# A change to a kernel

A Trainium2 kernel in raw Bass. Each change is traced through the code before it is run; then its result is given, and at the end why.

## The inputs

From the reference program:

~~~python
D_MODEL = 1024
BATCH = 1
SEQ = 256
DEPTH = 2
GRID_W = 64
CTX_LEN = 256
EPS = 1e-6
ROPE_BASE = 10000.0
F32 = jnp.float32
ML_HEADS = 4
ML_QK = 128
ML_V = 256
ML_CHUNK = 64
ML_QKW = ML_HEADS * ML_QK
ML_W = ML_HEADS * ML_V
SSD_HEADS = 16
SSD_P = 64
SSD_N = 64
SSD_GROUPS = 2
SSD_HPG = SSD_HEADS // SSD_GROUPS
SSD_CONV = 5
SSD_CHUNK = 64
SSD_W = SSD_HEADS * SSD_P
SSD_GN = SSD_GROUPS * SSD_N
SSD_XBC = SSD_W + 2 * SSD_GN
MLA_HEADS = 8
MLA_NOPE = 64
MLA_ROPE = 32
MLA_V = 64
MLA_Q_RANK = 384
MLA_KV_RANK = 256
MLA_SCALE = (MLA_NOPE + MLA_ROPE) ** -0.5
Q_BLOCK = 128
RW_HEADS = 16
RW_N = 64
RW_DECAY_RANK = 64
RW_A_RANK = 64
RW_GATE_RANK = 128
RW_W = RW_HEADS * RW_N
N_EXPERTS = 16
N_GROUPS = 4
EXPERTS_PER_GROUP = N_EXPERTS // N_GROUPS
TOP_K = 2
EXPERT_FF = 512
AB_SPLITS = (ML_QKW, ML_QKW, ML_W, ML_W, 2 * ML_HEADS, 2 * ML_HEADS, SSD_W, SSD_XBC, 2 * SSD_HEADS)
AB_IN = sum(AB_SPLITS)
AB_OUT = ML_W + SSD_W
MLA_IN = sum(MLA_SPLITS)
RW_IN = sum(RW_SPLITS)
~~~

The reference program's inputs, by name, type and shape:

~~~text
x: float32 [1, 256, 1024]
c: float32 [1, 1024]
ctx: float32 [1, 256, 1024]
c_ctx: float32 [1024]
w_mod: float32 [2, 1024, 6144]
b_mod: float32 [2, 6144]
norm_g: float32 [2, 4, 1024]
ab_w_in: float32 [1, 1024, 5424]
ab_w_out: float32 [1, 2048, 1024]
ml_i_bias: float32 [1, 2, 4]
ml_f_bias: float32 [1, 2, 4]
ml_norm: float32 [1, 1024]
ssd_conv_w: float32 [1, 5, 1280]
ssd_conv_b: float32 [1, 1280]
ssd_dt_bias: float32 [1, 2, 16]
ssd_a_log: float32 [1, 2, 16]
ssd_d: float32 [1, 16]
ssd_norm: float32 [1, 1024]
cd_w_in: float32 [1, 1024, 4128]
cd_w_out: float32 [1, 1536, 1024]
mla_qn: float32 [1, 384]
mla_w_uq: float32 [1, 384, 768]
mla_kvn: float32 [1, 256]
mla_w_ukv: float32 [1, 256, 1024]
rw_mu: float32 [1, 3456]
rw_w0: float32 [1, 2, 1024]
rw_w2: float32 [1, 2, 64, 1024]
rw_a0: float32 [1, 2, 1024]
rw_a2: float32 [1, 2, 64, 1024]
rw_g2: float32 [1, 128, 1024]
rw_kk: float32 [1, 1024]
rw_ka: float32 [1, 1024]
rw_rk: float32 [1, 16, 64]
rw_ln: float32 [1, 1024]
router_w: float32 [1024, 16]
router_bias: float32 [16]
exp_w_gate: float32 [2, 16, 1024, 512]
exp_w_up: float32 [2, 16, 1024, 512]
exp_w_down: float32 [2, 16, 512, 1024]
sh_w_gate: float32 [2, 1024, 512]
sh_w_up: float32 [2, 1024, 512]
sh_w_down: float32 [2, 512, 1024]
~~~

## The kernel

This version passes the check below. Parts that the changes do not touch are left out, as marked.

~~~python
from contextlib import ExitStack
import numpy as np
import concourse.bass as bass
from concourse import mybir
F32 = mybir.dt.float32
F32R = mybir.dt.float32r
ALU = mybir.AluOpType
ACT = mybir.ActivationFunctionType
AX = mybir.AxisListType
P = 128
D = 1024
KD = D // P
NC_, NL = 256, 256
T = NC_ + NL
# ... lines 15 to 19 left out
AH, NOPE, ROPE, AV = 8, 64, 32, 64
HD = NOPE + ROPE
# ... lines 22 to 24 left out
L = 64
# ... lines 26 to 43 left out
NVT = -(-NVEC // P)
# ... lines 45 to 48 left out
def constants():
# ... lines 50 to 59 left out
    for st, inc in (((s < t), (s <= t)), ((s > t), (s >= t))):
# ... lines 61 to 68 left out
    one = np.ones((P, 2, 8, L), np.float32)
# ... lines 70 to 72 left out
    rows = NL // 64
# ... lines 74 to 82 left out
        self.known, self.new, self.block = known, {}, 0
# ... lines 84 to 89 left out
    def tick(self, *labels):
        self.n += 1
        for label in map(self.steps.name, labels):
            self.steps.new[label] = [self.name, self.n]
        return 1
# ... lines 95 to 98 left out
    def wait_ge(self, sem, value):
        if sem is not None and self.waited.get(id(sem), 0) < value:
            self.waited[id(sem)] = value
            self.e.wait_ge(sem, value)
def program(nc, A, out, known):
    steps = Steps(known)
    with ExitStack() as ctx:
        def sb(name, shape):
            return ctx.enter_context(nc.sbuf_tensor(name, shape, F32))
        def semaphore(name):
            return ctx.enter_context(nc.semaphore(name))
        pe_done, act_done = semaphore("tensor_steps_done"), semaphore("scalar_steps_done")
        dve_done, pool_done = semaphore("vector_steps_done"), semaphore("gpsimd_steps_done")
        done = {"pe": pe_done, "act": act_done, "dve": dve_done, "pool": pool_done}
        pe, act, dve, pool = (Engine(n, s, steps) for n, s in done.items())
        sp = Engine("sp", None, steps)
        def at(label):
            name, value = steps.known.get(steps.name(label), (None, 0))
            return done.get(name), value
# ... lines 118 to 138 left out
        scratch = sb("scratch", [P, T])
# ... lines 140 to 144 left out
        with nc.sbuf_tensor("arena", [P, 35000], F32) as arena:
            pass
        ctx.enter_context(nc.sbuf_tensor("arena_for_experts", [P, PARTS], F32))
        parts = ctx.enter_context(nc.sbuf_tensor("parts", [P, 35000 - PARTS], F32R))
        banks = ctx.enter_context(nc.psum_tensor("banks", [P, 8, 512], F32))
        ps = [banks[:, i, :] for i in range(8)]
# ... lines 151 to 194 left out
        for n_, c_ in (("r", C_R), ("rk", C_RK), ("rv", C_RV)):
# ... lines 196 to 209 left out
        def stream_weights(last):
            while issued[0] <= min(last + NSLOT, len(pieces) - 1):
# ... lines 212 to 214 left out
                src, kt, n = pieces[i]
# ... lines 216 to 262 left out
        def mms(o, pairs, first=True, last=True):
# ... lines 264 to 276 left out
        def load_all():
            xin = region(0, TT, D)
            rows = region(4096, NVT, P)
            def sp_():
# ... lines 281 to 285 left out
                flat = {"norm_g": "l a (r p) -> (l a r) p", "b_mod": "l (r p) -> (l r) p", "c": "l (r p) -> (l r) p",
                        "c_ctx": "(r p) -> r p", "ssd_conv_w": "l a (r p) -> (l a r) p", "rw_w0": "l a (r p) -> (l a r) p",
                        "rw_a0": "l a (r p) -> (l a r) p", "rw_rk": "l (r q) n -> (l r) (q n)"}
                for n_, k_ in VEC_PARTS:
                    pat = flat.get(n_, "l (r p) -> (l r) p")
                    kw = {"q": 2} if n_ == "rw_rk" else {"p": P}
                    src = A[n_].rearrange(pat, **kw)
                    a0 = VEC[n_]
# ... lines 294 to 374 left out
        def modulation():
            rows = region(30000, 4, 512)
# ... lines 377 to 412 left out
        def rms_block(tag, src, n, cols, dim, use, sq_at, pool_=None, beside=None, sp_=None):
# ... lines 414 to 551 left out
        def scans(src, dst_f, dst_b, op, first):
            n = src[0].shape[0]
            unit = (ones if op == ALU.add else zeros)[0:n, 0:1]
            how = (ALU.mult, ALU.add) if op == ALU.add else (ALU.add, ALU.max)
# ... lines 556 to 801 left out
        def mlstm_out():
            sq = a_e.rearrange("p a b c -> p (a b) c")
            inv = a_q
            beside = Beside([0, 1, 2, 3, 4, 5], 4, [(0, 24, mod[:, 0:24])])
# ... lines 806 to 828 left out
        def ssd_prepare():
# ... lines 830 to 846 left out
            def read(e, copy, j):
                e.wait_ge(*at(("xt", j)))
                if j < 8:
                    tt, half = divmod(j, 2)
# ... lines 851 to 863 left out
        def ssd():
# ... lines 865 to 869 left out
            def pe_():
# ... lines 871 to 881 left out
                for it in range(n):
                    hd, d, p, hf = head(it)
                    if it + 2 < n:
                        expo(it + 2)
                    if hf == 0 and d == 0 and p >= 2:
                        pe.wait_ge(*at(("y read", p - 2)))
                    o = ps[4 + p % 2][64 * hf:64 * hf + 64]
                    for k, (s, spans) in enumerate(SPAN[d]):
                        pe.wait_ge(*at(("W", it, s)))
# ... lines 891 to 904 left out
            def dve_():
# ... lines 906 to 912 left out
                for it in range(n):
                    hd, d, p, hf = head(it)
                    if it + 1 < n:
                        mask(it + 1)
                    for s, spans in SPAN[d]:
                        dve.wait_ge(*at(("E", it, s)))
                        for c0, c1 in spans:
                            e = weights_of[it % 3][:, s, c0:c1]
                            nc.vector.scalar_tensor_tensor(
                                e, e, c_dt[:, s, d * SSH + hd:d * SSH + hd + 1], a_cb[:, hd // 8, s, c0:c1],
                                ALU.mult, ALU.mult).then_inc(dve_done, dve.tick(("W", it, s)))
# ... lines 924 to 938 left out
        def out_projection(l, mix, kt, c0, y, high_at, low_at, w_at):
# ... lines 940 to 961 left out
            def act_():
                def split_high(t):
# ... lines 964 to 966 left out
                    nc.scalar.activation(w_high[:, t % 2], landed(t), ACT.Copy).then_inc(act_done, act.tick(("w high", t)))
                split_high(0)
                split_high(1)
                for k in range(kt):
                    nc.scalar.activation(mix_high[:, k, :], mix[:, k, :], ACT.Copy).then_inc(act_done, act.tick(("mix high", k)))
# ... lines 972 to 977 left out
            def dve_():
# ... lines 979 to 981 left out
                for j in range(8):
                    dve.wait_ge(*at(("op", j)))
                    nc.vector.tensor_copy(y[:, j, c0:T], ps[j][:, 0:T - c0]).then_inc(dve_done, dve.tick(("op", "read", j)))
            block(pe_, act_, dve_, pool_, last=("out", l, 3))
        def out_projection_whole(l, mix, kt, c0, y):
# ... lines 987 to 993 left out
            def act_():
                for j in range(0, 8, 2):
                    act.wait_ge(*at(("op", j)))
                    nc.scalar.activation(y[:, j, c0:T], ps[j][:, 0:n], ACT.Copy).then_inc(act_done, act.tick(("op", "read", j)))
            def dve_():
                for j in range(1, 8, 2):
                    dve.wait_ge(*at(("op", j)))
                    nc.vector.tensor_copy(y[:, j, c0:T], ps[j][:, 0:n]).then_inc(dve_done, dve.tick(("op", "read", j)))
# ... lines 1002 to 1011 left out
        m_table = region(10168, 96).bitcast(mybir.dt.uint32)
        m_xt = region(8560, 2, KD, 2 * BLOCK)
        m_th = region(9584, 2, 2, 2 * BLOCK)
        m_vtok = region(4096, TT, D)
# ... lines 1016 to 1022 stand in the diff
        def moe_block(l, c0):
            n, nt, nb = T - c0, (T - c0) // P, n_blocks(l)
            in_place = [len(range(p, nb, 3)) for p in range(3)]
            first_of = [sum(in_place[:p]) for p in range(3)]
            ng = (nb + 1) // 2
            y0, x0, w0 = moe_blocks_before[0], x_pairs_before[0], list(loads_before)
# ... lines 1029 to 1034 left out
            def expert_weights(place, k):
                x = ring[:, (piece_at[("sh", l, 0)] + k) % NSLOT, :] if place == 2 else rooms[place][:, SLOT * k:SLOT * k + SLOT]
                return x.rearrange("p (k n) -> p k n", k=(8, 8, 4)[k])
# ... lines 1038 to 1048 left out
            sums, roots = m_t[:, 1600:1600 + nt], m_t[:, 1604:1604 + nt]
            aff, sel, rank, mask, weight, gates, slot1, late = range(8)
            lower, number, block_no = m_rc[:, 0:16].rearrange("p (i j) -> p i j", i=4), m_rc[:, 16:32], m_rc[:, 32:80]
            limits = m_rc[:, 80:80 + n // BLOCK - 1]
            slots = slot_ids.rearrange("p (t a) -> p t a", t=TT)
# ... lines 1054 to 1093 stand in the diff
            def pe_():
                for t in range(nt):
                    c = slice(c0 + t * P, c0 + t * P + P)
                    mms(ps[0][:, t * NE:(t + 1) * NE], [(m_v[:, k, c], m_rw[:, k, :]) for k in range(KD)]).then_inc(pe_done, pe.tick("logits"))
                for j in range(2 * nt):
                    t, half = divmod(j, 2)
# ... lines 1100 to 1124 left out
                for d in range(2 * nt):
                    t, half = divmod(d, 2)
# ... lines 1127 to 1134 left out
                    mms(ps[2 + d % 5], [(m_silu[:, k, t * P:(t + 1) * P], w[:, k, 512 * half:512 * half + 512]) for k in range(4)]).then_inc(
# ... lines 1136 to 1147 left out
                for t in range(nt):
                    pe.wait_ge(*at(("y scaled", t)))
                    for k in range(KD):
                        at_ = 256 * (k % 2) + P * (t % 2)
# ... lines 1152 to 1159 left out
            def turn_x(g):
                pe.wait_ge(x_landed[(x0 + g) % 2], 32 * ((x0 + g) // 2 + 1))
                pe.wait_ge(*at("positions used"))
                pe.wait_ge(*at(("x out", g - 1)))
                for k in range(KD):
                    m = nc.tensor.transpose(ps[7][:, k * 64:(k + 1) * 64], m_x[0:64, g % 2, k * P:(k + 1) * P], ident[0:64, 0:64])
# ... lines 1166 to 1173 stand in the diff
                for k in range(4 * part, 4 * part + 4):
                    x = m_xt[:, g % 2, k, BLOCK * (i % 2):BLOCK * (i % 2) + BLOCK]
                    for half in range(2):
# ... lines 1177 to 1184 stand in the diff
                pe.wait_ge(*at(("hidden out", i - 1)))
                for c in range(2):
                    m = nc.tensor.transpose(ps[2][:, c * 64:(c + 1) * 64], m_hid[0:64, c * P:(c + 1) * P], ident[0:64, 0:64])
                m.then_inc(pe_done, pe.tick(("hidden turned", i)))
            def down(i):
# ... lines 1190 to 1192 left out
                pe.wait_ge(down_landed[p], 16 * (w0[p] + i // 3 + 1))
                w = expert_weights(p, 2)
                for k in range(4):
                    half, c = divmod(k, 2)
# ... lines 1197 to 1200 left out
                m.then_inc(pe_done, pe.tick(("down", i)))
            def act_():
                act.wait_ge(*at("logits"))
                nc.scalar.activation(t16[aff], ps[0][:, 0:NE * nt].rearrange("p (t g e) -> p t g e", t=nt, g=4), ACT.Sigmoid).then_inc(act_done, act.tick("affinities"))
                for j in range(0, 2 * nt, 2):
                    act.wait_ge(*at(("tokens", j)))
                    nc.scalar.activation(m_vtok[:, j // 2, 0:512], ps[1 + j % 5], ACT.Copy).then_inc(act_done, act.tick(("tokens out", j)))
# ... lines 1208 to 1210 left out
                def load_x(g):
                    for j in range(2):
                        nc.scalar.dma_start(m_x[BLOCK * j:BLOCK * j + BLOCK, g % 2, :], x_sorted[rows_of(min(2 * g + j, nb - 1)), :]).then_inc(
# ... lines 1214 to 1218 left out
                def x_out(g):
                    act.wait_ge(*at(("x turned", g)))
                    act.wait_ge(*at(("gate up", 2 * g - 3)))
                    nc.scalar.activation(m_xt[:, g % 2].rearrange("p k t -> p (k t)"), ps[7], ACT.Copy).then_inc(act_done, act.tick(("x out", g)))
# ... lines 1223 to 1229 left out
                for i in range(nb + 2):
                    if i >= 2:
                        store_y(i - 2)
                    if i < nb:
                        act.wait_ge(*at(("gate up", i)))
# ... lines 1235 to 1241 left out
                for t in range(nt):
# ... lines 1243 to 1245 left out
                    nc.scalar.activation(roots[:, t:t + 1], sums[:, t:t + 1], ACT.Sqrt, bias=epsc[:], scale=1.0 / D).then_inc(act_done, act.tick(("y root", t)))
# ... lines 1247 to 1273 left out
            def route_slots():
# ... lines 1275 to 1294 left out
                used, expert, new = block_row[:, 0, :], block_row[:, 0, :], block_row[:, 1, :]
# ... lines 1296 to 1308 left out
            def dve_():
                one = nc.vector.scalar_tensor_tensor
# ... lines 1311 to 1324 left out
                for i in range(nb + 1):
                    if i > 0:
                        dve.wait_ge(*at(("hidden turned", i - 1)))
                        dve.wait_ge(*at(("down", i - 3)))
# ... lines 1329 to 1407 left out
        def project_mla():
# ... lines 1409 to 1419 left out
            def pool_():
# ... lines 1421 to 1424 left out
                for k in range(3):
                    dst = n_uqs[:, k, :].rearrange("p (h r) -> p h r", h=AH)
                    src = n_uq[:, k, :].rearrange("p (h x) -> p h x", h=AH)[:, :, NOPE:HD]
# ... lines 1428 to 1456 left out
        def attention_heads():
# ... lines 1458 to 1468 left out
            def dve_():
                for hd in range(AH):
                    dve.wait_ge(*at(("ah", 2 * hd)))
                    o, t = ps[(2 * hd) % 8], tmp[r, hd % 2, 0:NL]
                    one = nc.vector.scalar_tensor_tensor
# ... lines 1474 to 1489 left out
        def attention():
            n = 2 * AH
            neg, total, inv = n_stat[:, 0], n_stat[:, 1], n_stat[:, 2]
            def pe_():
# ... lines 1494 to 1498 left out
                for j in range(n):
# ... lines 1500 to 1509 left out
                    if hd % 2 == 0 and jt == 0:
                        pe.wait_ge(*at(("att read", hd // 2 - 2)))
                    rows = slice(64 * (hd % 2), 64 * (hd % 2) + 64)
                    mms(ps[4 + (hd // 2) % 2][rows, jt * P:(jt + 1) * P], [(n_vt[:, s, hd * AV:(hd + 1) * AV], n_pt[:, j % 2, s * P:(s + 1) * P]) for s in range(TT)]).then_inc(pe_done, pe.tick(("O", j)))
            def dve_():
                for j in range(n):
# ... lines 1516 to 1520 left out
                    if j % 4 == 3:
                        dve.wait_ge(*at(("O", j)))
                        nc.vector.tensor_copy(b_att[:, j // 4, :], ps[4 + (j // 4) % 2][:, 0:NL]).then_inc(dve_done, dve.tick(("att read", j // 4)))
            def act_():
                def turn(j):
                    act.wait_ge(*at(("turned", j)))
                    act.wait_ge(*at(("O", j - 2)))
                    nc.scalar.activation(n_pt[:, j % 2, :], ps[2 + j % 2], ACT.Copy).then_inc(act_done, act.tick(("PT", j)))
# ... lines 1529 to 1535 left out
        def project_rwkv():
# ... lines 1537 to 1565 left out
            def act_():
                def split_high(j):
# ... lines 1568 to 1570 left out
                    nc.scalar.activation(w_high[:, j % 2], landed(j), ACT.Copy).then_inc(act_done, act.tick(("w high", j)))
                split_high(0)
                split_high(1)
                for k in range(KD):
                    nc.scalar.activation(u_high[:, k, :], b_u[:, k, :], ACT.Copy).then_inc(act_done, act.tick(("u high", k)))
                for j, (_, _, dst, _) in enumerate(jobs):
# ... lines 1577 to 1581 left out
                    nc.scalar.activation(raw[:, j % 2, s, 1:257], ps[j % 8].rearrange("p (s t) -> p s t", s=2)[:, s],
                                                  ACT.Copy).then_inc(act_done, act.tick(("rw", "read", j)))
# ... lines 1584 to 1586 left out
            def dve_():
# ... lines 1588 to 1591 left out
                for j, (_, _, dst, m) in enumerate(jobs):
                    dve.wait_ge(*at(("rw", "read", j)))
# ... lines 1594 to 1596 left out
                    one = nc.vector.scalar_tensor_tensor
# ... lines 1598 to 1617 left out
        def key_norms():
# ... lines 1619 to 1647 left out
            def pool_():
                make_pick(pick)
                nc.gpsimd.memset(b_y, 0.0).then_inc(pool_done, pool.tick())
                for d in range(2):
                    nc.gpsimd.memset(st[d]["S"], 0.0).then_inc(pool_done, pool.tick())
            block(pe_, act_, dve_, pool_)
        ringflat = ring[:].rearrange("p s n -> p (s n)")
        def staging(d):
            def at(i):
                a = 512 * i
                flat = arena[:, 24064 + a:24064 + a + 8 * L] if d == 0 else ringflat[:, a:a + 8 * L]
                return flat.rearrange("p (h t) -> p h t", t=L)
# ... lines 1660 to 1667 stand in the diff
        natural = ("a", "b", "k", "r", "S", "Y1", "Y", "z", "za")
        banks_taken, bank_user = [0], [{}, {}]
        def rwkv_round(n, main, front):
            seg, i = main or (None, None)
            next_seg, j = front or (None, None)
            now = [dict(s, a=s[f"a{n % 2}"], r=s[f"r{n % 2}"], end=s[f"end{n % 2}"], sw=s[f"a{1 - n % 2}"], G=s[f"r{1 - n % 2}"],
                        Pexc=s[f"a{1 - n % 2}"], Pinc=s[f"r{1 - n % 2}"], next_a=s[f"a{1 - n % 2}"], next_r=s[f"r{1 - n % 2}"],
                        next_end=s[f"end{1 - n % 2}"]) for s in st]
            bank_no = {}
            def at_(label):
                return at((n,) + label)
# ... lines 1679 to 1685 stand in the diff
                c = first_column(seg, j, d) - base
                return x[:, :, c:c + L]
            def half(d, hf, n_):
                x = hf if d == 0 or n_ in natural else 1 - hf
# ... lines 1690 to 1702 stand in the diff
                        m = nc.tensor.matmul(view(d, n_)[half(d, hf, n_), p, :], now[d][a][rows, p, :], now[d][b][rows, p, :],
                                             start=q == 0, stop=q == len(pairs) - 1)
                    return m
                four = (0, 0), (1, 1), (0, 1), (1, 0)
                def both(n_, pairs):
                    for p in range(8):
# ... lines 1709 to 1714 stand in the diff
                            m = head(n_, pairs, d, p, hf)
                    m.then_inc(pe_done, pe.tick((n, n_ + " product", d)))
                def turned(n_, x):
                    for p in range(8):
                        for d, hf in four:
                            rows = slice(64 * hf, 64 * hf + 64)
                            m = nc.tensor.matmul(view(d, n_)[half(d, hf, n_), p, :], x[d][rows, p, :], ident[rows, rows], start=True, stop=True)
                    m.then_inc(pe_done, pe.tick((n, n_ + " product", 0), (n, n_ + " product", 1)))
                def low_rank(n_, w, x):
                    for p in range(8):
                        for d, hf in ((0, 0), (1, 1), (0, 1), (1, 0)):
                            rows, c = slice(64 * d, 64 * d + 64), first_column(next_seg, j, d)
                            m = nc.tensor.matmul(view(d, n_)[64 * hf:64 * hf + 64, p, :], w[rows, p * P + 64 * hf:p * P + 64 * hf + 64],
                                                 x[rows, c:c + L], start=True, stop=True)
                    m.then_inc(pe_done, pe.tick((n, n_ + " product", 0), (n, n_ + " product", 1)))
                def ready(n_, d, *labels):
                    bank_free(n_, d)
                    for label in labels:
                        pe.wait_ge(*at_((label, d)))
                if main:
                    take_bank("X")
                    for d in range(2):
                        bank_free("X", d)
                        pe.wait_ge(*at_last(("a", d)))
                        pe.wait_ge(*at_last(("b", d)))
                    both("X", [("b", "a")])
                    take_bank("bt")
# ... lines 1742 to 1751 stand in the diff
                        pe.wait_ge(*at_last(("k", d)))
                    turned("kt", [s["k"] for s in st])
                    take_bank("AK")
                    for d in range(2):
                        bank_free("AK", d)
# ... lines 1757 to 1770 left out
                if seg == 1:
                    take_bank("RB")
                    for d in range(2):
                        bank_free("RB", d)
# ... lines 1775 to 1788 stand in the diff
                        each("D4t", [("D2", "D2t")], d)
                    take_bank("vt")
                    for d in range(2):
                        bank_free("vt", d)
                    turned("vt", [chunk(b_v, seg, i, d) for d in range(2)])
                    take_bank("T4")
                    for d in range(2):
                        ready("T4", d, "T2", "D4t")
                        each("T4", [("D4t", "T")], d)
                    take_bank("D8t")
# ... lines 1799 to 1809 stand in the diff
                        bank_free("za", d)
                    low_rank("za", b_a2, b_al)
                if seg == 1:
                    take_bank("RK")
# ... lines 1814 to 1816 left out
                if main:
# ... lines 1818 to 1825 left out
                    take_bank("N")
                    for d in range(2):
                        ready("N", d, "T8", "Ot")
                        each("N", [("Ot", "T")], d)
                    take_bank("V1")
# ... lines 1831 to 1853 stand in the diff
                        ready("S", d, "U", "bt", "kt")
                    both("S", [("bt", "U"), ("kt", "vt")])
                if seg == 1:
                    take_bank("Y")
                    for d in range(2):
                        ready("Y", d, "RB", "RK")
                    both("Y", [("U", "RB"), ("vt", "RK")])
            def act_round():
                def fn(d, label, o, x, f=ACT.Copy, **kw):
                    nc.scalar.activation(o, x, f, **kw).then_inc(act_done, act.tick((n, label, d)))
                def copied(n_, d):
# ... lines 1865 to 1870 stand in the diff
                    for p in range(8):
                        m = nc.scalar.activation(x[:, p, :], view(d, n_)[:, p, :], ACT.Tanh, scale=0.5,
                                                 bias=half_bias[:, i, 8 * d + p:8 * d + p + 1])
                    m.then_inc(act_done, act.tick((n, n_ + " read", d), (n, "tanh " + n_, d)))
                    act.wait_ge(*at_(("tanh " + n_, d)))
                    fn(d, label, x, x, scale=0.5, bias=0.5)
                def decays(d):
                    s = now[d]
                    act.wait_ge(*at_(("G-sw", d)))
                    fn(d, "Pinv", s["Pinv"], s["G"], ACT.Exp, scale=LWC)
                    fn(d, "Pinc", s["Pinc"], s["G"], ACT.Exp, scale=-LWC)
                    fn(d, "Pexc", s["Pexc"], s["Pexc"], ACT.Exp, scale=-LWC)
# ... lines 1883 to 1888 stand in the diff
                        copied("D2", d)
                    for d in range(2):
                        copied("D2t", d)
                if front:
                    for d in range(2):
# ... lines 1894 to 1899 stand in the diff
                    for d in range(2):
                        copied("vt", d)
                if front:
                    decays(0)
                if main:
                    for d in range(2):
                        copied("D8t", d)
                if front:
                    decays(1)
# ... lines 1909 to 1917 stand in the diff
                    dve.step(ins, *[(n, n_, d) for n_ in names])
                def mask(d, k):
                    return b_rmask[:, d, k, :].unsqueeze(1).to_broadcast([P, 8, L])
                def masked(n_, source, d, k, *names):
                    dve.wait_ge(*at_((source + " product", d)))
                    go(vmul(now[d][n_], view(d, source), mask(d, k)), d, n_, *names)
                def scan_decay(d):
                    s = now[d]
                    dve.wait_ge(*at_(("sw", d)))
                    flat = [x.rearrange("p h t -> p (h t)") for x in (s["G"], b_restart[:, d].rearrange(
                        "p (h t) -> p h t", t=L), s["sw"])]
                    if d:
                        flat = [x[:, ::-1] for x in flat]
                    go(v.tensor_tensor_scan(flat[0], flat[1], flat[2], 0.0, ALU.mult, ALU.add), d, "G")
                    go(vsub(s["Pexc"], s["G"], s["sw"]), d, "G-sw")
                def add_power(n_, d):
                    s = now[d]
                    dve.wait_ge(*at_((n_ + " product", d)))
                    go(vadd(s["T"], s["T"], view(d, n_)), d, n_, n_ + " read")
                def substituted(n_, d):
                    s = now[d]
# ... lines 1939 to 1950 stand in the diff
                    for d in range(2):
                        go(vadd(now[d]["T"], now[d]["D"], stackid[:].unsqueeze(1).to_broadcast([P, 8, L])), d, "T1")
                    if seg == 1:
                        for d in range(2):
# ... lines 1955 to 1960 left out
                if main:
# ... lines 1962 to 1966 left out
                    for d in range(2):
                        s = now[d]
                        dve.wait_ge(*at_(("W1", d)))
                        dve.wait_ge(*at_(("W product", d)))
# ... lines 1971 to 1976 stand in the diff
                        dve.wait_ge(*at_(("Pexc", d)))
                        go(v.scalar_tensor_tensor(s["next_a"], s["Pexc"], -1.0, chunk(b_kk, next_seg, j, d), ALU.mult, ALU.mult), d, "a")
                        go(v.tensor_copy(s["next_end"], s["Pinc"][:, :, (L - 1) * (1 - d)]), d, "end")
                    for d in range(2):
                        s = now[d]
                        dve.wait_ge(*at_(("A kk", d)))
# ... lines 1983 to 1987 left out
                if seg == 1:
                    for d in range(2):
                        dve.wait_ge(*at_(("Y1 product", d)))
                        y = chunk(b_y, 1, i, d, NC_)
                        go(vadd(y, y, view(d, "Y1")), d, "Y1 read")
                if front:
# ... lines 1994 to 1997 left out
                    for d in range(2):
                        s = now[d]
                        dve.wait_ge(*at_(("t k", d)))
                        go(vmul(s["k"], s["t"], s["Pinv"]), d, "k")
                if main:
                    for d in range(2):
                        s = now[d]
                        end = s["end"].unsqueeze(2).to_broadcast([P, 8, L])
                        dve.wait_ge(*at_(("S product", d)))
                        go(vadd(s["S"], s["S"], view(d, "S")), d, "S read")
                        go(vmul(s["S"], s["S"], end), d, "S")
                    if seg == 1:
                        for d in range(2):
                            dve.wait_ge(*at_(("Y product", d)))
                            y = chunk(b_y, 1, i, d, NC_)
                            go(vadd(y, y, view(d, "Y")), d, "Y read")
            def pool_round():
                def go(ins, d, label):
                    pool.step(ins, (n, label, d))
# ... lines 2017 to 2020 left out
                if main:
                    pool.wait_ge(*at_(("RK product" if seg == 1 else "AK product", 1)))
                for d in range(2):
                    pool.wait_ge(*at_(("A", d)))
# ... lines 2025 to 2049 left out
        def rwkv_out():
            asum, bonus, sq = (region(24064 + 2048 * i, KD, NL) for i in range(3))
            root, pick = region(30208, NL, rows=16), region(30464, 30)
            def pe_():
# ... lines 2054 to 2064 left out
                for f in range(KD):
# ... lines 2066 to 2072 left out
                    mms(ps[3 + f % 3][:, 0:NL], [(b_g2[:, f * P:(f + 1) * P], b_gl)]).then_inc(pe_done, pe.tick(("gate", f)))
# ... lines 2074 to 2084 left out
            def dve_():
                one = nc.vector.scalar_tensor_tensor
# ... lines 2087 to 2096 left out
                for f in range(KD):
# ... lines 2098 to 2101 left out
                    dve.wait_ge(*at(("gate", f)))
# ... lines 2103 to 2107 left out
        def write_out():
# ... lines 2109 to 2117 left out
            def dve_():
                for j in range(4):
                    dve.wait_ge(*at(("turned", j)))
                    nc.vector.tensor_copy(o[:, j // 2, 512 * (j % 2):512 * (j % 2) + 512], ps[j]).then_inc(dve_done, dve.tick(("copied", j)))
            def sp_():
                for tt in range(2):
                    sp.wait_ge(*at(("copied", 2 * tt + 1)))
                    nc.sync.dma_start(out[0, tt * P:(tt + 1) * P, :], o[:, tt, :]).then_inc(output_written, 16)
                sp.wait_ge(output_written, 32)
# ... lines 2127 to 2176 left out
~~~

## The check

Each version is built for the chip and then run in the instruction-level simulator with its race detector on. The run must end, and the outputs must be finite and agree with the reference within bounds. A version can fail by a data race, a semaphore race, a deadlock, NaN or inf, wrong values, a read of memory that it has not written, or a refusal by the build. The simulator fills memory that was never written with NaN and refuses most reads of bytes that still belong to an earlier tile. The race detector takes semaphore waits and drains, with what follows from them, as order. Queue order serves between TensorE's matmuls and transposes, except in the row-tile case below; on another engine it does not order a compute instruction's write after an earlier compute instruction's read, whatever the distance. It also counts as data races, when nothing orders them, two engines on one PSUM bank and 32-partition quadrant, reads included; two matmuls from different row tiles of one tiling mode into one bank and quadrant; and two Pool instructions in which different Q7 cores both read or both write the same 16 partitions, the cores being counted from each operand's start partition. A wait on an engine's compute instruction covers its earlier compute instructions. Most reads of SBUF or PSUM bytes last written under another tensor's name are refused, padding included.

## Change 1, to the kernel above

~~~diff
--- before.py
+++ after.py
@@ -1016,7 +1016,7 @@
         m_silu = region(18616, 4, T)
         m_yg = region(10424, TT, 2, D)
         rooms = region(22712, 3 * SLOT), region(10424, 3 * SLOT)
-        gate_up_landed = [semaphore(f"gate_up_landed_{i}") for i in range(3)]
+        half_landed = [[semaphore(f"gate_up_half_{h}_landed_{i}") for i in range(3)] for h in range(2)]
         down_landed = [semaphore(f"down_landed_{i}") for i in range(3)]
         loads_before = [0, 0, 0]
         moe_blocks_before, x_pairs_before = [0], [0]
@@ -1054,40 +1054,44 @@
             slot_gates = slot_gate[:].rearrange("p (t a) -> p t a", t=TT)
             slot_rows = tiny[:, 8, :, 0:2]
             def sp_():
-                def load_part(i, k, expert, new=None):
-                    p = i % 3
-                    how = {} if new is None else {"cond": new}
-                    src = A[("exp_w_gate", "exp_w_up", "exp_w_down")[k]][l, bass.ds(expert, 1) if i else slice(0, 1)]
-                    nc.sync.dma_start(expert_weights(p, k), src.rearrange("o (k p) n -> p (o k) n", p=P), **how).then_inc(
-                        down_landed[p] if k == 2 else gate_up_landed[p], 16)
                 def number_at(b):
                     return nc.sync.value_load(m_table[0:1, b:b + 1], min_val=0, max_val=NE - 1)
-                for k in range(3):
-                    load_part(0, k, None)
+                def of_expert(name, i, expert):
+                    return A[name][l, bass.ds(expert, 1) if i else slice(0, 1)].rearrange("o (k p) n -> p (o k) n", p=P)
+                def load_half(i, h, expert, **how):
+                    p, k = i % 3, slice(4 * h, 4 * h + 4)
+                    nc.sync.dma_start(expert_weights(p, 0)[:, k, :], of_expert("exp_w_gate", i, expert)[:, k, :], **how).then_inc(half_landed[h][p], 16)
+                    nc.sync.dma_start(expert_weights(p, 1)[:, k, :], of_expert("exp_w_up", i, expert)[:, k, :], **how).then_inc(half_landed[h][p], 16)
+                def load_down(i, expert, **how):
+                    nc.sync.dma_start(expert_weights(i % 3, 2), of_expert("exp_w_down", i, expert), **how).then_inc(down_landed[i % 3], 16)
+                load_half(0, 0, None)
+                load_half(0, 1, None)
+                load_down(0, None)
                 sp.wait_ge(*at("block table"))
                 second, third = number_at(block_of(1)), number_at(block_of(2))
-                load_part(1, 0, second)
-                load_part(1, 1, second)
+                load_half(1, 0, second)
+                load_half(1, 1, second)
                 for k in range(2):
                     sp.wait_ge(*at(("let go", piece_at[("sh", l, k)])))
-                    load_part(2, k, third)
+                load_half(2, 0, third)
+                load_half(2, 1, third)
                 sp.wait_ge(*at(("let go", piece_at[("sh", l, 2)])))
-                load_part(1, 2, second)
-                load_part(2, 2, third)
-                def load_down(i, expert, new):
-                    sp.wait_ge(*at(("down", i - 3)))
-                    load_part(i, 2, expert, new)
+                load_down(1, second)
+                load_down(2, third)
                 for i in range(3, nb):
                     b = block_of(i)
                     expert = number_at(b)
                     new = nc.sync.value_load(m_table[0:1, 48 + b:49 + b], min_val=0, max_val=1)
+                    sp.wait_ge(*at(("first half", i - 3)))
+                    load_half(i, 0, expert, cond=new)
                     sp.wait_ge(*at(("gate up", i - 3)))
-                    load_part(i, 0, expert, new)
-                    load_part(i, 1, expert, new)
+                    load_half(i, 1, expert, cond=new)
                     if i > 3:
-                        load_down(i - 1, *before)
-                    before = expert, new
-                load_down(nb - 1, *before)
+                        sp.wait_ge(*at(("down", i - 4)))
+                        load_down(i - 1, before, cond=before_new)
+                    before, before_new = expert, new
+                sp.wait_ge(*at(("down", nb - 4)))
+                load_down(nb - 1, before, cond=before_new)
                 if issued[0] < len(pieces):
                     sp.wait_ge(*at(("down", max(range(2, nb, 3)))))
                     stream_weights(issued[0] - 1)
@@ -1166,8 +1170,8 @@
                 m.then_inc(pe_done, pe.tick(("x turned", g)))
             def gate_up(i, part):
                 p, g, o = i % 3, i // 2, ps[i % 2]
+                pe.wait_ge(half_landed[part][p], 32 * (w0[p] + i // 3 + 1))
                 if part == 0:
-                    pe.wait_ge(gate_up_landed[p], 32 * (w0[p] + i // 3 + 1))
                     pe.wait_ge(*at(("x out", g)))
                     pe.wait_ge(*at(("hidden", i - 2)))
                 up, gate = expert_weights(p, 1), expert_weights(p, 0)
@@ -1177,8 +1181,7 @@
                         c, r = slice(256 * half, 256 * half + 256), BLOCK * half
                         nc.tensor.matmul(o[r:r + BLOCK, 0:256], x, up[:, k, c], start=k == 0, stop=k == KD - 1)
                         m = nc.tensor.matmul(o[64 + r:64 + r + BLOCK, 0:256], x, gate[:, k, c], start=k == 0, stop=k == KD - 1)
-                if part == 1:
-                    m.then_inc(pe_done, pe.tick(("gate up", i)))
+                m.then_inc(pe_done, pe.tick(("gate up" if part else "first half", i)))
             def turn_hidden(i):
                 pe.wait_ge(*at(("hidden", i)))
                 pe.wait_ge(*at(("shared out", 2 * nt - 1)))
@@ -1660,8 +1663,18 @@
             s = {n_: at(i) for i, n_ in enumerate(
                 ("a0", "a1", "r0", "r1", "vt", "Ot", "RB", "RK", "D", "Dt", "D2", "D2t", "T", "S", "A", "t", "Pinv", "AK", "bt", "kt"))}
             s.update(b=s["A"], k=s["t"])
-            s.update(D4=s["D"], D4t=s["Dt"], D8t=s["D2t"], W=s["Dt"], N=s["D"], V1=s["D2"], V2=s["D2t"], V3=s["Dt"], U=s["D2t"])
-            flat = arena[:, 34304:34320] if d == 0 else ringflat[:, 11776:11792]
+            s.update(D4=s["D"], D4t=s["Dt"], D8t=s["D2t"], V1=s["D2"], V2=s["D2t"], V3=s["Dt"], U=s["D2t"])
+            s["W"] = (scratch[:] if d == 0 else arena[:, 0:512]).rearrange("p (h t) -> p h t", t=L)
+            s["N"] = ringflat[:, 10240 + 1024 * d:11264 + 1024 * d].rearrange("p (h t) -> p h t", t=2 * L)
+            place = {n_: i for i, n_ in enumerate(("a0", "a1", "r0", "r1", "vt", "Ot", "RB", "RK", "D", "Dt", "D2", "D2t", "T", "S", "A"))}
+            def beside(x, y):
+                a, b = 512 * place[x], 512 * place[y]
+                flat = arena[:, 24064 + a:] if d == 0 else ringflat[:, a:]
+                return flat[:, 0:2 * (b - a)].rearrange("p (s h t) -> p h s t", s=2, t=L) if b - a == 512 else \
+                    flat[:, 0:2 * (b - a)].rearrange("p (s x) -> p s x", s=2)[:, :, 0:512].rearrange("p s (h t) -> p h s t", t=L)
+            s["T D2"] = beside("D2", "T")
+            s["S b"] = beside("S", "A")
+            flat = arena[:, 34304 + 16 * d:34320 + 16 * d]
             s["end0"], s["end1"] = flat[:, 0:8], flat[:, 8:16]
             return s
         st = [staging(0), staging(1)]
@@ -1679,7 +1692,11 @@
             def at_last(label):
                 return at((n - 1,) + label)
             def view(d, n_):
-                return ps[4 * d + bank_no[n_]].rearrange("p (h t) -> p h t", t=L)
+                i, side = bank_no[n_]
+                if side is None:
+                    return ps[4 * d + i].rearrange("p (h t) -> p h t", t=L)
+                pair = banks[:, 4 * d + i:4 * d + i + 2, :].rearrange("p b (h s t) -> p (b h) s t", s=2, t=L)
+                return pair if side == 2 else pair[:, :, side, :]
             def first_column(seg, j, d):
                 return seg * 256 + (j * L if d == 0 else 192 - j * L)
             def chunk(x, seg, j, d, base=0):
@@ -1690,13 +1707,20 @@
                 return slice(64 * x, 64 * x + 64)
             def pe_round():
                 def take_bank(n_):
-                    bank_no[n_] = banks_taken[0] % 4
+                    bank_no[n_] = banks_taken[0] % 4, None
                     banks_taken[0] += 1
-                def bank_free(n_, d):
-                    if bank_no[n_] in bank_user[d]:
-                        m, user = bank_user[d][bank_no[n_]]
-                        pe.wait_ge(*at((m, user + " read", d)))
-                    bank_user[d][bank_no[n_]] = (n, n_)
+                def take_pair(n_, left, right):
+                    if banks_taken[0] % 4 == 3:
+                        banks_taken[0] += 1
+                    i = banks_taken[0] % 4
+                    banks_taken[0] += 2
+                    bank_no[n_], bank_no[left], bank_no[right] = (i, 2), (i, 0), (i, 1)
+                def bank_free(n_, d, *users):
+                    i, side = bank_no[n_]
+                    for b in (i, i + 1) if side == 2 else (i,):
+                        for m, user in bank_user[d].get(b, ()):
+                            pe.wait_ge(*at((m, user + " read", d)))
+                        bank_user[d][b] = tuple((n, u) for u in users or (n_,))
                 def head(n_, pairs, d, p, hf):
                     for q, (a, b) in enumerate(pairs):
                         rows = half(d, hf, a)
@@ -1709,6 +1733,24 @@
                         for d, hf in four:
                             m = head(n_, pairs, d, p, hf)
                     m.then_inc(pe_done, pe.tick((n, n_ + " product", 0), (n, n_ + " product", 1)))
+                def both_wide(n_, a, b, left, right):
+                    for p in range(8):
+                        for d, hf in four:
+                            rows = half(d, hf, a)
+                            m = nc.tensor.matmul(view(d, n_)[half(d, hf, left), p, :, :], now[d][a][rows, p, :], now[d][b][rows, p, :, :],
+                                                 start=True, stop=True)
+                    m.then_inc(pe_done, pe.tick(*[(n, x + " product", d) for x in (left, right) for d in range(2)]))
+                def each_wide(n_, a, b, left, right, d):
+                    for p in range(8):
+                        for hf in range(2):
+                            rows = half(d, hf, a)
+                            m = nc.tensor.matmul(view(d, n_)[half(d, hf, left), p, :, :], now[d][a][rows, p, :], now[d][b][rows, p, :, :],
+                                                 start=True, stop=True)
+                    m.then_inc(pe_done, pe.tick((n, left + " product", d), (n, right + " product", d)))
+                def with_n(n_, x, d):
+                    for p in range(8):
+                        m = nc.tensor.matmul(view(d, n_)[:, p, :], now[d]["N"][:, p, :], now[d][x][:, p, :], start=True, stop=True)
+                    m.then_inc(pe_done, pe.tick((n, n_ + " product", d)))
                 def each(n_, pairs, d):
                     for p in range(8):
                         for hf in range(2):
@@ -1742,10 +1784,11 @@
                     for d in range(2):
                         bank_free("bt", d)
                     turned("bt", [s["b"] for s in st])
-                    take_bank("Xt")
-                    for d in range(2):
-                        bank_free("Xt", d)
-                    both("Xt", [("a", "b")])
+                    take_pair("W1 Xt", "W1", "Xt")
+                    for d in range(2):
+                        bank_free("W1 Xt", d, "W1", "Xt")
+                        pe.wait_ge(*at_last(("S", d)))
+                    both_wide("W1 Xt", "a", "S b", "W1", "Xt")
                     take_bank("kt")
                     for d in range(2):
                         bank_free("kt", d)
@@ -1775,14 +1818,12 @@
                         pe.wait_ge(*at_last(("r", d)))
                     both("RB", [("b", "r")])
                 if main:
-                    take_bank("T2")
-                    for d in range(2):
-                        ready("T2", d, "T1", "D2", "D2t")
-                        each("T2", [("D2t", "T")], d)
-                    take_bank("D4")
-                    for d in range(2):
-                        ready("D4", d)
-                        each("D4", [("D2t", "D2")], d)
+                    take_pair("D4 T2", "D4", "T2")
+                    for d in range(2):
+                        bank_free("D4 T2", d, "D4", "T2")
+                        for label in ("T1", "D2", "D2t"):
+                            pe.wait_ge(*at_((label, d)))
+                        each_wide("D4 T2", "D2t", "T D2", "D4", "T2", d)
                     take_bank("D4t")
                     for d in range(2):
                         ready("D4t", d)
@@ -1799,11 +1840,6 @@
                     for d in range(2):
                         ready("D8t", d, "D4")
                         each("D8t", [("D4", "D4t")], d)
-                    take_bank("W1")
-                    for d in range(2):
-                        bank_free("W1", d)
-                        pe.wait_ge(*at_last(("S", d)))
-                    both("W1", [("a", "S")])
                 if front:
                     take_bank("za")
                     for d in range(2):
@@ -1831,23 +1867,17 @@
                     for d in range(2):
                         ready("V1", d, "W")
                         each("V1", [("T", "W")], d)
-                    take_bank("V2")
-                    for d in range(2):
-                        ready("V2", d, "V1", "N")
-                        each("V2", [("N", "V1")], d)
-                    take_bank("V3")
-                    for d in range(2):
-                        ready("V3", d, "V2")
-                        each("V3", [("N", "V2")], d)
-                    take_bank("U")
-                    for d in range(2):
-                        ready("U", d, "V3")
-                        each("U", [("N", "V3")], d)
                 if seg == 1:
                     take_bank("Y1")
                     for d in range(2):
                         bank_free("Y1", d)
                     both("Y1", [("S", "r")])
+                if main:
+                    for one, x, ready_ in (("V2", "V1", ("V1", "N", "N right")), ("V3", "V2", ("V2",)), ("U", "V3", ("V3",))):
+                        take_bank(one)
+                        for d in range(2):
+                            ready(one, d, *ready_)
+                            with_n(one, x, d)
                 if main:
                     take_bank("S")
                     for d in range(2):
@@ -1865,6 +1895,12 @@
                     act.wait_ge(*at_((n_ + " product", d)))
                     nc.scalar.activation(now[d]["W" if n_ == "W1" else n_], view(d, n_), ACT.Copy).then_inc(
                         act_done, act.tick((n, n_, d), (n, n_ + " read", d)))
+                def copied_n(d):
+                    act.wait_ge(*at_(("N product", d)))
+                    act.wait_ge(*at((0, "N zero", d)))
+                    nc.scalar.activation(now[d]["N"][0:64, :, 0:L], view(d, "N")[0:64], ACT.Copy).then_inc(act_done, act.tick((n, "N", d)))
+                    nc.scalar.activation(now[d]["N"][64:128, :, L:2 * L], view(d, "N")[64:128], ACT.Copy).then_inc(
+                        act_done, act.tick((n, "N right", d), (n, "N read", d)))
                 def squashed(n_, d, dst, label, i):
                     x = now[d][dst]
                     act.wait_ge(*at_((n_ + " product", d)))
@@ -1883,6 +1919,9 @@
                 if main:
                     for d in range(2):
                         copied("bt", d)
+                    copied("W1", 1)
+                    act.wait_ge(*at_(("Xt read", 0)))
+                    copied("W1", 0)
                     for d in range(2):
                         copied("kt", d)
                     for d in range(2):
@@ -1894,6 +1933,7 @@
                         squashed("z", d, "sw", "sw", 0)
                 if main:
                     for d in range(2):
+                        act.wait_ge(*at_(("T2 read", d)))
                         copied("D4", d)
                     for d in range(2):
                         copied("D4t", d)
@@ -1909,9 +1949,9 @@
                     for d in range(2):
                         squashed("za", d, "A", "A", 1)
                 if main:
-                    for n_ in ("W1", "N", "V1"):
-                        for d in range(2):
-                            copied(n_, d)
+                    copied_n(0)
+                    for d in range(2):
+                        copied("V1", d)
             def dve_round():
                 v = nc.vector
                 def go(ins, d, *names):
@@ -1939,12 +1979,16 @@
                     dve.wait_ge(*at_(("V1", d)))
                     dve.wait_ge(*at_((n_ + " product", d)))
                     go(vadd(s[n_], view(d, n_), s["V1"]), d, n_, n_ + " read")
+                if not main:
+                    for d in range(2):
+                        go(v.memset(st[d]["N"], 0.0), d, "N zero")
                 if main:
                     for d in range(2):
                         masked("D", "X", d, 2, "X read")
                     for d in range(2):
+                        if d:
+                            dve.wait_ge(*at_(("W1 read", d)))
                         masked("Dt", "Xt", d, 4)
-                    for d in range(2):
                         masked("Ot", "Xt", d, 5, "Xt read")
                     for d in range(2):
                         masked("AK", "AK", d, 0, "AK read")
@@ -1971,6 +2015,10 @@
                         go(vadd(s["W"], s["W"], view(d, "W")), d, "W", "W read")
                     for d in range(2):
                         add_power("T8", d)
+                    s = now[1]
+                    dve.wait_ge(*at_(("N product", 1)))
+                    go(v.tensor_copy(s["N"][0:64, :, 0:L], view(1, "N")[0:64]), 1, "N")
+                    go(v.tensor_copy(s["N"][64:128, :, L:2 * L], view(1, "N")[64:128]), 1, "N right", "N read")
                 if front:
                     for d in range(2):
                         s = now[d]
~~~

### Trace

1. The diff, in its order.
- `gate_up_landed[3]` becomes `half_landed[2][3]`.
- `sp_` loads gate and up in k-halves; the down loads keep their room.
- `gate_up` waits per part and ticks "first half" as well as "gate up".
- `staging`: W moves to `scratch` or `arena[:, 0:512]`, N to ring 10240..12288, `end` to arena 34304..34336. Views "T D2" and "S b" are added.
- `view`, `take_pair` and `bank_free` allow a product pair over two PSUM banks.
- Matmul helpers `both_wide`, `each_wide` and `with_n` are added.
- W1 joins Xt, and T2 joins D4. Y1 moves ahead of V2. V2, V3 and U use a block-diagonal N.
- ACT: W1 is copied early, D4 waits on "T2 read", and `copied_n(0)` is added.
- DVE: N is zeroed when there is no main, Dt/Ot are reordered, and N for d=1 is copied here.

2. MoE semaphore counts. `load_half` issues two DMAs with 16 each on `half_landed[h][p]`, so 32 per load. The PE waits `32 * (w0[p] + i // 3 + 1)` on `half_landed[part][p]`. With w0=0: i=0 waits 32, i=3 waits 64 and i=6 waits 96, all on p=0. Can the load for i=3 fill the count for i=0? Half 0 of i=3 is issued after `("first half", 0)`, which is ticked by a matmul behind the wait for 32. Half 1 is issued after `("gate up", 0)`. Each 32 is therefore consumed before the next increments start.

3. MoE overwrite. Part 0 reads `range(0, 4)` of both gate and up, and `load_half(i, 0)` writes `slice(0, 4)` of both. "First half" sits on the last matmul of part 0, and the Trainium skill's TensorE page says matmuls complete in program order, so one increment covers them all. Part 1 with k 4..8 is guarded by "gate up". For i=2 both "let go" waits come before either half, so the gate and up slots are both free; the down slot still waits for the third piece. `load_down(1)` stays behind that wait, protecting `m_silu` at 18616 = 10424 + 8192.

4. Down loads. The old call for i-1 waited on `("down", i-4)`; the new loop writes the same number, and the tail waits `("down", nb - 4)`. At i=4 block 3 is loaded after down 0. The order matches the old one. No wait in SP asks for a matmul that needs a load still behind it.

5. Operand views. D2 is slot 10 and T slot 12, so b-a = 1024. The view splits 2048 columns in two and takes 512 of each: side 0 is D2, side 1 is T. `each_wide("D4 T2", "D2t", "T D2", "D4", "T2", d)` sends D2t·D2 to the left and D2t·T to the right, as the old pairs did. S (13) and A (14) are adjacent; b is A. So left is a·S = W1 and right is a·b = Xt. Output halves: W1, Xt, D4 and T2 are all outside `natural`, so left's half serves both sides.

6. PSUM shape. `banks[:, i:i+2]` as `p b (h s t) -> p (b h) s t` has h=4 per bank, with steps 512 = 4·128, so the merge is regular. Product p writes 128 contiguous columns in bank p//4, never across a bank. Each matmul has start and stop, so clearing other bits loses no sum. Row tile and output quadrant keep a one-to-one relation, and d=0 and d=1 use different banks.

7. Do ACT and DVE meet in the W1/Xt banks? ACT copies W1 for d=1, waits "Xt read" for d=0, then copies W1 for d=0. DVE does Dt and Ot for d=0 (the latter ticks "Xt read"), then waits "W1 read" for d=1. At each moment they are in banks of different d, or ordered. No circle: W1 for d=1 depends only on PE and bt, and Xt for d=0 only on PE. For D4/T2, ACT waits "T2 read" before D4 for each d.

8. Bank reuse and deadlock. `bank_free` records both users in both banks, and all four "read" labels are ticked. Case X=1, bt=2: the counter is at 3, is skipped, and the pair takes 0 and 1; it waits for "X read", which needs only the X product. Then kt takes 2 and waits for "bt read", the first copy on ACT. From a D4/T2 pair at i: D4t i+2, vt i+3, T4 i (D4 and T2 read, which it needs anyway). Towards the end the printed order is N, V1, Y1, V2, V3, U, S; with N at j, Y1 is j+2, V3 reuses j, U reuses j+1 and S reuses j+2, waiting for "Y1 read". DVE's substitution calls are left out; the wait right before "Y1 read" needs only a product issued before V2, and its printed place is before the S update. No cycle shows.

9. Is the early read of S fresh? PE waits `at_last(("S", d))`, ticked after the `end` multiply; the first main round uses key_norms' memset. b was awaited for X. DVE changes S only after the S product.

10. W storage. The W1 copy in round n overwrites what V1 read in round n-1; ACT waits on a later PE product, which covers V1. DVE waits on both W1 and W product before adding.

11. N. Off-diagonal blocks: DVE memsets `[P, 8, 128]` in round 0, which has no main. ACT waits `(0, "N zero", d)` before its first copy; d=1 is copied by DVE after "N product", whose PE chain covers the earlier memset. PE waits "N" and "N right" before `with_n`. Rows 0:64 feed columns 0:64 and rows 64:128 feed 64:128, equal to the old half-to-half products for both d. V1 holds all 128 partitions. Next round's N copies wait for an N product behind the last U. Is a reader also on the N bank? Only ACT for d=0 and only DVE for d=1, ticking "N read" last.

12. Space. SLOT is 4096 because `rooms[0]` ends at 22712 + 12288 = 35000, and old `end` reached ring column 11792, so the ring has at least three slots; N ends at 12288. `end` for d=1 ends at 34336, below 35000. Who else uses ring 10240..12288, arena 0..512 and `scratch` in these rounds stands in left-out lines. Staging already fills ring slots 0, 1 and half of slot 2, so weights cannot be streaming into those. What separates the round-0 memset from the last weight read in slot 2 is also left out.

13. Engine legality. ACT and DVE read PSUM and write SBUF; memset is DVE on SBUF. `with_n` has K=128, M=128, N=64.

14. Weighing. No fault is established. The riskiest access is the shared W1/Xt bank read by two engines; `act.wait_ge(*at_(("Xt read", 0)))` and `dve.wait_ge(*at_(("W1 read", d)))` close it. What remains is the unseen tenancy of the new W and N places. The forecast is a pass.

Verdict before the run: it passes the check (chance of passing: 75 in 100).

### Result

The version passed the check. It also gave the right result on a Trainium2 chip.

## Why change 1 passed

A near version failed with a data race:

~~~text
PsumBankConflict: PSUM bank conflict (core 0): Activation READ(banks) and the earlier DVE READ(banks) both use PSUM bank 0, partitions 0-31, and nothing orders them: the earlier instruction is DVE instruction #994 and engine Activation is only synchronized with DVE instructions through #989.
Prior Instruction I-19823 : DVE TensorTensor wait:S[tensor_steps_done]>=649 out=[dt.float32@arena_set+28672:[[35000, 128], [1, 512]]] in=[dt.float32@banks_set+64:[[4096, 128], [128, 8], [1, 64]], dt.float32@arena_set+768:[[35000, 128], [0, 8], [1, 64]]] op=AluOpType.mult  update:S[vector_steps_done]++1
[cut]
~~~

From that version to this one:

~~~diff
--- before.py
+++ after.py
@@ -1920,6 +1920,7 @@
                     for d in range(2):
                         copied("bt", d)
-                    for d in range(2):
-                        copied("W1", d)
+                    copied("W1", 1)
+                    act.wait_ge(*at_(("Xt read", 0)))
+                    copied("W1", 0)
                     for d in range(2):
                         copied("kt", d)
@@ -1933,4 +1934,5 @@
                 if main:
                     for d in range(2):
+                        act.wait_ge(*at_(("T2 read", d)))
                         copied("D4", d)
                     for d in range(2):
@@ -1985,6 +1987,7 @@
                         masked("D", "X", d, 2, "X read")
                     for d in range(2):
+                        if d:
+                            dve.wait_ge(*at_(("W1 read", d)))
                         masked("Dt", "Xt", d, 4)
-                    for d in range(2):
                         masked("Ot", "Xt", d, 5, "Xt read")
                     for d in range(2):
~~~

The change puts W1 and Xt side by side in one pair of PSUM banks, and ACT evacuates W1 while DVE evacuates Xt. The check counts two engines reading one bank and 32-partition quadrant without order as a data race. The Trainium skill's PSUM page says the same of hardware, reads against reads and disjoint columns included.

The order holds in both directions. For d=0, ACT runs `act.wait_ge(*at_(("Xt read", 0)))` before `copied("W1", 0)`; "Xt read" is ticked by Ot, after Dt. For d=1, DVE runs `dve.wait_ge(*at_(("W1 read", d)))` before Dt, while ACT copies W1 for d=1 first. `act.wait_ge(*at_(("T2 read", d)))` does the same for the D4/T2 pair.

The near version lacks these waits. Its message names DVE #994, reading `banks_set+64` in steps of 128 and writing arena column 28672 = 24064 + 9·512. That is `masked("Dt", "Xt", d, 4)` for d=0. The Activation read in bank 0 is not named; it can only be `copied("W1", 0)`, since `bank_free` puts the pair behind the earlier reads of the bank and every later user of the bank behind "Xt read".

The trace in hindsight. Step 7 decided it: it asked whether ACT and DVE meet in the W1/Xt banks, and step 14 quoted both waits. 

Recounted: pair at banks 0 and 1 when X=1 and bt=2; V3, U and S reuse j, j+1 and j+2 with Y1 present; N ends at 12288; d=1 `end` ends at 34336; room 10424 + 8192 = 18616.

Step 12 rested on left-out lines for the tenancy of ring, arena 0..512 and `scratch`; the "T2 read" producer in steps 7 and 8 and the substitution calls in step 8 are partly left out too. The pass settles those doubts for the simulator, and the right result on the chip is reported separately.

To carry over. When a change packs two products into one PSUM bank, check for each bank and quadrant that the engines evacuating them are ordered by a wait, even where both only read and their columns differ.
